# Conditioned linear recurrence, gated linear attention and product-key expert block

A Trainium2 kernel in raw Bass, and a series of changes to it. Each change is traced through the code, then its result is given.

The kernel runs three stages in turn: `conditioning_and_lru`, `gated_linear_attention` and `peer_block`. Each stage gives the sync, Pool, scalar, tensor and vector engines a queue of their own, and the queues are ordered by counting semaphores. The first stage normalises and scales the input into `raw`, splits it into a high part `hh` and a low part `hl`, and projects these with weights that Pool splits into `wh` and `wl`. The second stage loops over four heads and eight chunks, taking projections through `ps_a` and `ps_b`, scores through `ps_s`, and values from `V`. The third stage builds key products in `Wk`, scores and selects experts, gathers their rows with Pool's indirect DMAs, and accumulates in `ps_acc`.

## The inputs

The reference program's inputs, by name, type and shape:

~~~text
x: float32 [1, 1024, 1024]
c: float32 [1, 1024]
w_ada: float32 [1, 1024, 6144]
b_ada: float32 [1, 6144]
norm_pre_mix: float32 [1, 1024]
norm_post_mix: float32 [1, 1024]
w_in: float32 [1, 1024, 7184]
w_alpha: float32 [1, 16, 512]
b_alpha: float32 [1, 512]
gla_norm: float32 [1, 1024]
conv_w: float32 [1, 4, 1024]
conv_b: float32 [1, 1024]
lru_w_a: float32 [1, 8, 128, 128]
lru_b_a: float32 [1, 8, 128]
lru_w_x: float32 [1, 8, 128, 128]
lru_b_x: float32 [1, 8, 128]
lru_lambda: float32 [1, 1024]
w_out: float32 [1, 1024, 1024]
norm_pre_ffn: float32 [1, 1024]
norm_post_ffn: float32 [1, 1024]
peer_w_query: float32 [1, 1024, 2048]
peer_sub_keys: float32 [1, 8, 2, 128, 128]
peer_u: float32 [1, 16384, 1024]
peer_v: float32 [1, 16384, 1024]
~~~

## The kernel

This version passes the check below. Parts that the changes do not touch are left out, as marked.

~~~python
from contextlib import ExitStack
import concourse.bass as bass
from concourse import mybir
F32 = mybir.dt.float32
F32R = mybir.dt.float32r
U32 = mybir.dt.uint32
ALU = mybir.AluOpType
ACT = mybir.ActivationFunctionType
AX = mybir.AxisListType
P = 128
D = 1024
T = 1024
KC = D // P
TC = T // P
HALF = 512
EPS = 1e-6
HEADS, DK, DV, RANK = 4, 128, 256, 16
TAU = 16.0
LEVELS = 7
NPAR = 8
SCAN_C = 8.0
GELU_A, GELU_B = 0.044715, 0.7978845608028654
MODS = 6
PH, NK, TOPK = 8, 128, 16
SLOTS = PH * TOPK
NEG = -3.0e38
# ... lines 27 to 36 left out
    def end(self, count):
        base, n, per = self.outer.pop()
        assert self.n == per, (self.n, per)
        self.base, self.n = base, n + count * per
# ... lines 41 to 44 left out
def conditioning_and_lru(nc, ctx, keep, a, mod_dram, merged_dram):
    hh, hl, ident = keep["hh"], keep["hl"], keep["ident"]
    Q = 256
    CQ = Q // P
    MOD1 = 2 * D // Q
    with ExitStack() as scope:
        def sb(name, shape, dt=F32):
            return scope.enter_context(nc.sbuf_tensor(name, shape, dt))
        def sem(name):
            return ctx.enter_context(nc.semaphore(name))
        ps_xl, ps_xg, ps_gb, ps_gate = (scope.enter_context(nc.psum_tensor(n, [P, T], F32)) for n in ("ps_xl", "ps_xg", "ps_gb", "ps_gate"))
# ... lines 56 to 103 left out
        def _(sp):
            def load_ada(m, s):
                sp.dma_start(ada[:, s], a["w_ada"][bass.ds(m, 1)].rearrange("o p k c -> p (o k) c")).then_inc(ada_in[s], 16)
                sp.dma_start(ada_bias[:, s], a["b_ada"][bass.ds(m, 1), :].broadcast_to([P, Q])).then_inc(ada_in[s], 16)
            sp.dma_start(cT[:], a["cT"]).then_inc(small_in, 16)
            sp.dma_start(gain[:], a["gain1"]).then_inc(small_in, 16)
            sp.dma_start(par[:], a["lru_par"]).then_inc(small_in, 16)
            sp.dma_start(ident[:], a["ident"]).then_inc(small_in, 16)
            for s in range(2):
                load_ada(s, s)
            with sp.Fori(1, MOD1 // 2) as g:
                for s in range(2):
                    sp.wait_ge(ada_ready, 2 * g + s - 1)
                    sp.wait_ge(mod_out, 2 * g + s - 1)
                    load_ada(2 * g + s, s)
            for i in range(3):
                sp.dma_start(wt[:, i], a["w_lru"][0, i]).then_inc(w_in[i], 16)
            sp.dma_start(wgate[:], a["lru_w"][0]).then_inc(wg_in, 16)
            with sp.Fori(0, KC) as j:
                for s in range(2):
                    sp.wait_ge(ada_ready, MOD1 + 2 * j + s - 1)
                    sp.wait_ge(mod_out, MOD1 + 2 * j + s - 1)
                    load_ada(MOD1 + 2 * j + s, s)
                for i in range(3):
                    sp.wait_ge(w_split, 3 * j + i + 1)
                    sp.dma_start(wt[:, i], a["w_lru"][bass.ds(j + 1, 1), i].rearrange("o p k c -> p (o k) c")).then_inc(w_in[i], 16)
                sp.wait_ge(p_gi, j + 1)
                sp.dma_start(wgate[:], a["lru_w"][bass.ds(j + 1, 1)].rearrange("o p g c -> p (o g) c")).then_inc(wg_in, 16)
            for i in range(3):
                sp.wait_ge(w_in[i], 16 * (KC + 1))
            sp.wait_ge(wg_in, 16 * (KC + 1))
        @block.gpsimd
        def _(pool):
# ... lines 137 to 141 left out
            with pool.Fori(1, TC // 2) as q:
                for s in range(2):
                    pool.wait_ge(x_scaled, 2 * q + s - 1)
                    pool.sem_inc(pool_go, 1)
                    pool.dma_start(xt[:, s], a["x"][bass.ds(2 * q + s, 1)].rearrange("o p d -> (o p) d")).then_inc(x_in[s], 16)
            def split(i, j):
                pool.wait_ge(w_in[i], 16 * (j + 1))
                pool.wait_ge(projected[i], j)
                pool.sem_inc(pool_go, 1)
                g.tensor_copy(wh[:, i], wt[:, i]).then_inc(w_hi, 1)
                pool.wait_ge(w_hi, 3 * j + i + 1)
                g.tensor_tensor(wl[:, i], wt[:, i], wh[:, i], ALU.subtract).then_inc(w_split, 1)
            for i in range(3):
                split(i, 0)
            with pool.Fori(0, KC) as j:
                for i in range(3):
                    if i == 2:
                        for s in range(2):
                            pool.wait_ge(mod_out, MOD1 + 2 * j + s + 1)
                            pool.sem_inc(pool_go, 1)
                            pool.dma_start(mod_dram[:, bass.ds((2 * j + s) * Q, Q)], mod[:, s]).then_inc(mod_stored[s], 16)
                    split(i, j + 1)
                pool.wait_ge(lru_out, j + 1)
                pool.sem_inc(pool_go, 1)
                pool.dma_start(merged_dram[:, bass.ds(j, 1), :].rearrange("p o t -> p (o t)"), lru[:]).then_inc(lru_stored, 16)
            for s in range(2):
                pool.wait_ge(mod_stored[s], 16 * KC)
            pool.wait_ge(lru_stored, 16 * KC)
        @block.scalar
        def _(act):
            S = nc.scalar
            act.wait_ge(small_in, 64)
            S.activation(cact[:], cT[:], ACT.Tanh, scale=0.5).then_inc(c_tanh, 1)
            act.wait_ge(par_abs, 1)
            S.activation(ptmp[:, 1], ptmp[:, 0], ACT.Exp, scale=-1.0).then_inc(par_exp, 1)
            act.wait_ge(consts, 2)
            def turned(c, s):
                act.wait_ge(x_turned, c + 1)
                S.activation(raw[:, :, bass.ds(c * P, P)], (ps_xl, ps_xg)[s][:].rearrange("p (k t) -> p k t", k=KC), ACT.Copy).then_inc(raw_out, 1)
            with act.Fori(0, TC // 2) as q:
                for s in range(2):
# ... lines 183 to 185 left out
                    act.wait_ge(x_rstd, c)
                    S.activation(junk, xt[:, s], ACT.Square, scale=D ** -0.5, accum_out=ss[:, s:s + 1]).then_inc(x_sq, 1)
                    act.wait_ge(x_sq, c + 1)
                    S.activation(ss[:, s:s + 1], ss[:, s:s + 1], ACT.Sqrt, bias=eps[:]).then_inc(x_root, 1)
                    act.wait_ge(x_rstd, c + 1)
                    act.wait_ge(x_turned, c)
                    S.activation(xn, xt[:, s], ACT.Copy, scale=rstd[:, s:s + 1]).then_inc(x_scaled, 1)
                    turned(c, s)
            act.wait_ge(cols_ready, 1)
            act.wait_ge(raw_out, TC)
            for k in range(KC):
                S.activation(hh[:, k], raw[:, k], ACT.Identity, scale=cols[:, KC + k:KC + k + 1], bias=cols[:, k:k + 1]).then_inc(hi_out, 1)
            act.wait_ge(consts, 3)
            act.wait_ge(lo_out, KC)
            with act.Fori(0, KC) as j:
                act.wait_ge(projected[0], j + 1)
                act.wait_ge(xc_ready, j)
                S.activation(xlp[:, 3:3 + T], ps_xl[:], ACT.Copy).then_inc(xl_out, 1)
                act.wait_ge(projected[1], j + 1)
                act.wait_ge(lru_out, j)
                S.activation(xg, ps_xg[:], ACT.Copy).then_inc(xg_out, 1)
                act.wait_ge(pin_ready, j + 1)
                S.activation(tg, pin, ACT.Tanh, scale=GELU_B).then_inc(tg_out, 1)
                act.wait_ge(projected[2], j + 1)
                S.activation(tb, ps_gb[:], ACT.Tanh, scale=0.5).then_inc(tb_out, 1)
                act.wait_ge(p_gr, j + 1)
                act.wait_ge(parj_ready, j + 1)
                S.activation(tr, ps_gate[:], ACT.Tanh, scale=0.5, bias=parj[:, 5:6]).then_inc(tr_out, 1)
                act.wait_ge(p_gi, j + 1)
                S.activation(ti, ps_xl[:], ACT.Tanh, scale=0.5, bias=parj[:, 6:7]).then_inc(ti_out, 1)
                act.wait_ge(nla_ready, j + 1)
                S.activation(av, tr, ACT.Exp, scale=-1.0).then_inc(a_out, 1)
                S.activation(th, tr, ACT.Tanh).then_inc(th_out, 1)
                act.wait_ge(mu2_ready, j + 1)
                S.activation(mu, mu, ACT.Sqrt).then_inc(mu_root, 1)
        @block.tensor
        def _(pe):
            def ada_columns(m, s):
                pe.wait_ge(ada_ready, m + 1)
                nc.tensor.matmul(ada_banks[s], ones[:], ada_sum[:, s], start=True, stop=True).then_inc(ada_done, 1)
            pe.wait_ge(consts, 1)
            pe.wait_ge(small_in, 64)
# ... lines 228 to 266 left out
        def _(dve):
            v = nc.vector
            step = Chain(dve, dve_step)
            SUMS = KC - 1
# ... lines 271 to 277 left out
            def mod_tile(m, s):
                dve.wait_ge(ada_done, m + 1)
                v.tensor_tensor(mod[:, s], ada_banks[s], ada_bias[:, s], ALU.add).then_inc(mod_out, 1)
                dve.wait_ge(mod_out, m + 1)
            dve.wait_ge(small_in, 64)
            lam = par[:].rearrange("p (j q) -> p j q", q=NPAR)[:, :, 7]
            v.scalar_tensor_tensor(ptmp[:, 0], lam, -1.0, lam, ALU.mult, ALU.max).then_inc(par_abs, 1)
# ... lines 285 to 294 left out
                    mod_tile(m, s)
                    step(v.tensor_tensor(diag.rearrange("p (k c) -> p k c", k=CQ), mod[:, s].rearrange("p (k c) -> p k c", k=CQ),
                                         ident[:].unsqueeze(1).broadcast_to([P, CQ, P]), ALU.mult))
                    step(v.tensor_reduce(cols[:, bass.ds(m * CQ, CQ)], diag.rearrange("p (k c) -> p k c", k=CQ), AX.X, ALU.add))
            step.end(MOD1 // 2)
            v.scalar_tensor_tensor(cols[:, KC:], cols[:, KC:], 1.0, gain[:], ALU.add, ALU.mult).then_inc(cols_ready, 1)
            dve.wait_ge(cols_ready, 1)
            for k in range(KC):
                dve.wait_ge(hi_out, k + 1)
                v.tensor_scalar(raw[:, k], raw[:, k], cols[:, KC + k:KC + k + 1], cols[:, k:k + 1], ALU.mult, ALU.add).then_inc(h_out, 1)
                dve.wait_ge(h_out, k + 1)
                v.tensor_tensor(hl[:, k], raw[:, k], hh[:, k], ALU.subtract).then_inc(lo_out, 1)
            dve.wait_ge(par_exp, 1)
            step(v.tensor_scalar(ptmp[:, 2], ptmp[:, 1], 2.0, None, ALU.add))
            step(v.reciprocal(ptmp[:, 3], ptmp[:, 2]))
            step(v.tensor_tensor(ptmp[:, 2], ptmp[:, 1], ptmp[:, 3], ALU.mult))
            step(v.tensor_tensor(ptmp[:, 3], ptmp[:, 2], ptmp[:, 2], ALU.mult))
            step(v.tensor_scalar(ptmp[:, 4], ptmp[:, 3], 1.0 / 17, None, ALU.mult))
            for m in (15, 13, 11, 9, 7, 5, 3):
                step(v.scalar_tensor_tensor(ptmp[:, 4], ptmp[:, 4], 1.0 / m, ptmp[:, 3], ALU.add, ALU.mult))
            step(v.scalar_tensor_tensor(ptmp[:, 4], ptmp[:, 4], 1.0, ptmp[:, 2], ALU.add, ALU.mult))
            step(v.tensor_scalar(ptmp[:, 0], lam, -0.5 * SCAN_C, 0.0, ALU.mult, ALU.max))
            step(v.scalar_tensor_tensor(lam, ptmp[:, 4], SCAN_C, ptmp[:, 0], ALU.mult, ALU.add))
            halves = par[:].rearrange("p (j q) -> p j q", q=NPAR)[:, :, 5:7]
            step(v.tensor_scalar(halves, halves, 0.5, None, ALU.mult))
            dve.wait_ge(lo_out, KC)
            v.memset(xlp[:, 0:3], 0.0).then_inc(consts, 1)
            with dve.Fori(0, KC) as j:
                step.loop(j, 2 * SUMS + 3 + 1 + 4 + 3)
                v.tensor_copy(parj[:], par[:, bass.ds(j * NPAR, NPAR)]).then_inc(parj_ready, 1)
                dve.wait_ge(xl_out, j + 1)
                dve.wait_ge(parj_ready, j + 1)
# ... lines 327 to 357 left out
def gated_linear_attention(nc, ctx, keep, a, merged_dram):
    hh, hl, ident = keep["hh"], keep["hl"], keep["ident"]
    TILES = 8
    NL = LEVELS + 1
    with ExitStack() as scope:
        def sb(name, shape, dt=F32):
            return scope.enter_context(nc.sbuf_tensor(name, shape, dt))
        def sem(name):
            return ctx.enter_context(nc.semaphore(name))
        ps_a = scope.enter_context(nc.psum_tensor("ps_a", [P, T], F32))
        ps_b = scope.enter_context(nc.psum_tensor("ps_b", [P, T], F32))
        ps_s = scope.enter_context(nc.psum_tensor("ps_s", [P, NL * P], F32))
        ps_o = scope.enter_context(nc.psum_tensor("ps_o", [P, HALF], F32))
        ps_t = scope.enter_context(nc.psum_tensor("ps_t", [P, HALF], F32))
# ... lines 372 to 384 left out
        V = sb("V", [P, TC, DV])
        oT = sb("oT", [P, 2, T])
        zl, cum = oT[:, 0], oT[:, 1]
        X = sb("X", [P, LEVELS, T])
# ... lines 389 to 394 left out
        S = sb("S", [P, 2, P])
# ... lines 396 to 428 left out
        def _(sp):
            sp.dma_start(w_al, a["w_al"]).then_inc(al_in, 16)
            sp.dma_start(masks[:], a["masks"]).then_inc(small_in, 16)
            sp.dma_start(hpar[:], a["head_par"]).then_inc(small_in, 16)
            def load_tile(n, s):
                sp.dma_start(wt[:, s], a["w_head"][bass.ds(n, 1)].rearrange("o p k c -> p (o k) c")).then_inc(wt_in[s], 16)
            def mix_at(h):
                return merged_dram[:, bass.ds(2 * h, 2), :]
            for s in range(2):
                load_tile(s, s)
            sp.dma_start(w_alpha[:], a["w_alpha"][0]).then_inc(wal_in, 16)
            sp.dma_start(mix[:], mix_at(0)).then_inc(mix_in, 16)
            def head(h, last):
                for i in range(2, TILES if last else TILES + 2):
                    sp.wait_ge(w_split, TILES * h + i - 1)
                    load_tile(TILES * h + i, i % 2)
                    if i == 3 and not last:
                        sp.wait_ge(z_done, h + 1)
                        sp.dma_start(w_alpha[:], a["w_alpha"][bass.ds(h + 1, 1)].rearrange("o r c -> (o r) c")).then_inc(wal_in, 16)
                sp.wait_ge(head_out, h + 1)
                sp.dma_start(mix_at(h), mix[:]).then_inc(merged_out, 16)
                sp.wait_ge(merged_out, 16 * (h + 1))
                if not last:
                    sp.dma_start(mix[:], mix_at(h + 1)).then_inc(mix_in, 16)
            with sp.Fori(0, HEADS - 1) as h:
                head(h, False)
            head(HEADS - 1, True)
        @block.gpsimd
        def _(pool):
            nc.gpsimd.memset(eps[:], EPS).then_inc(const, 1)
            g = nc.gpsimd
            g.memset(ones[:], 1.0).then_inc(const, 1)
            pool.wait_ge(al_in, 16)
            g.tensor_copy(w_alh[:], w_al).then_inc(al_hi, 1)
            pool.wait_ge(al_hi, 1)
            g.tensor_tensor(w_all[:], w_al, w_alh[:], ALU.subtract).then_inc(al_split, 1)
            def split(h, i):
                n = TILES * h + i
                pool.wait_ge(wt_in[i % 2], 16 * (TILES // 2 * h + i // 2 + 1))
                pool.sem_inc(pool_go, 1)
                g.tensor_copy(wh[:, i % 4], wt[:, i % 2]).then_inc(w_hi, 1)
                pool.wait_ge(w_hi, n + 1)
                g.tensor_tensor(wl[:, i % 4], wt[:, i % 2], wh[:, i % 4], ALU.subtract).then_inc(w_split, 1)
            def gate_tiles(h):
                for i, (used, count) in enumerate(((q_done, 1), (k_done, 1), (v_done, 2), (v_done, 2))):
                    pool.wait_ge(used, count * (h + 1))
                    split(h, 4 + i)
            for i in range(4):
                split(0, i)
            with pool.Fori(0, HEADS - 1) as h:
                gate_tiles(h)
                for i in range(4):
                    pool.wait_ge(rg_done, TC * h + 2 * (i + 1))
                    split(h + 1, i)
            gate_tiles(HEADS - 1)
        @block.scalar
        def _(act):
            act.wait_ge(const, 1)
            act.wait_ge(al_done, 1)
            nc.scalar.activation(alow[:], ps_a[0:RANK, :], ACT.Copy).then_inc(al_out, 1)
            with act.Fori(0, HEADS) as h:
                act.wait_ge(z_done, h + 1)
                act.wait_ge(hp_ready, h + 1)
                act.wait_ge(head_out, h)
                nc.scalar.activation(zl, ps_a[:], ACT.Abs, bias=hp[:, 0:1]).then_inc(z_abs, 1)
                act.wait_ge(z_abs, 2 * h + 1)
                nc.scalar.activation(zl, zl, ACT.Exp, scale=-1.0).then_inc(z_abs, 1)
                act.wait_ge(z_abs, 2 * h + 2)
                nc.scalar.activation(zl, zl, ACT.Ln, bias=1.0).then_inc(l_out, 1)
                act.wait_ge(q_done, h + 1)
                act.wait_ge(s_done, TC * h)
                nc.scalar.activation(q[:], ps_b[:], ACT.Copy, scale=DK ** -0.5).then_inc(q_out, 1)
                act.wait_ge(k_done, h + 1)
                nc.scalar.activation(k[:], ps_a[:], ACT.Copy).then_inc(k_out, 1)
                for n in range(LEVELS):
                    half = P >> (n + 1)
                    pairs = X[:, n].rearrange("p (b w t) -> p b w t", w=2, t=half)
                    act.wait_ge(diff_ready, NL * h + n + 1)
                    nc.scalar.activation(pairs[:, :, 0], pairs[:, :, 0], ACT.Exp, scale=-1.0 / TAU)
                    nc.scalar.activation(pairs[:, :, 1], pairs[:, :, 1], ACT.Exp, scale=1.0 / TAU).then_inc(exp_out, 1)
                act.wait_ge(diff_ready, NL * h + NL)
                nc.scalar.activation(kd[:], kd[:], ACT.Exp, scale=-1.0 / TAU).then_inc(exp_out, 1)
                nc.scalar.activation(qe[:], cum, ACT.Exp, scale=1.0 / TAU).then_inc(exp_out, 1)
                nc.scalar.activation(elast[:], cum.rearrange("p (c t) -> p c t", t=P)[:, :, P - 1], ACT.Exp, scale=1.0 / TAU).then_inc(exp_out, 1)
                act.wait_ge(up_done, TC * h)
                for i, bank in enumerate((ps_b, ps_a)):
                    act.wait_ge(v_done, 2 * h + i + 1)
                    nc.scalar.activation(V[:, i * 4:(i + 1) * 4].rearrange("p c d -> p (c d)"), bank[:], ACT.Copy).then_inc(v_out, 1)
                def gate_half(u):
                    i, s = u // 2, u % 2
                    bank = ps_b[:, s * HALF:(s + 1) * HALF]
                    act.wait_ge(rg_done, TC * h + u + 1)
                    if i < 2:
                        nc.scalar.activation(gate[:, i, s * HALF:(s + 1) * HALF], bank, ACT.Copy).then_inc(r_raw, 1)
                    if u >= 2:
                        act.wait_ge(gate_step, TC * h + u - 1)
                    nc.scalar.activation(tnh[:, s], bank, ACT.Tanh, scale=0.5).then_inc(rg_out, 1)
                for i, bank in enumerate((ps_t, ps_o)):
                    act.wait_ge(kt_done, 2 * h + i + 1)
                    nc.scalar.activation(kdT[:, 4 * i:4 * i + 4].rearrange("p c d -> p (c d)"), bank[:], ACT.Copy).then_inc(kt_out, 1)
                def turned_out(c):
                    act.wait_ge(ot_done, TC * h + c + 1)
                    nc.scalar.activation(oT[:, :, c * P:(c + 1) * P], ps_t[:, 0:2 * P].rearrange("p (v t) -> p v t", v=2), ACT.Copy).then_inc(ot_out, 1)
                for c in range(TC):
                    gate_half(c)
                    n = TC * h + c
                    o = o_banks[c % 2]
                    act.wait_ge(o_done, n + 1)
                    nc.scalar.activation(junk[:], o, ACT.Square, scale=DV ** -0.5, accum_out=ss[:, c:c + 1]).then_inc(o_sq, 1)
                    act.wait_ge(o_sq, n + 1)
                    nc.scalar.activation(ss[:, c:c + 1], ss[:, c:c + 1], ACT.Sqrt, bias=eps[:]).then_inc(o_root, 1)
                    act.wait_ge(o_rstd, n + 1)
                    if c >= 2:
                        act.wait_ge(ot_done, n - 1)
                    nc.scalar.activation(on[:, c % 2], o, ACT.Copy, scale=rstd[:, c:c + 1]).then_inc(on_out, 1)
                    if c >= 1:
                        turned_out(c - 1)
                turned_out(TC - 1)
        @block.tensor
        def _(pe):
# ... lines 549 to 557 left out
            with pe.Fori(0, HEADS) as h:
# ... lines 559 to 579 left out
                def gate_half(u):
                    pe.wait_ge(w_split, TILES * h + 4 + u // 2 + 1)
                    if u < 2:
                        pe.wait_ge(v_out, 2 * h + 1)
                    else:
                        pe.wait_ge(rg_out, TC * h + u - 1)
                    project(ps_b, wh[:, u // 2], wl[:, u // 2], [u % 2]).then_inc(rg_done, 1)
                def scores(c):
                    cols = slice(c * P, (c + 1) * P)
                    bank = ps_s
                    if c >= 1:
                        pe.wait_ge(s_masked, TC * h + c)
                    if c == 0:
                        pe.wait_ge(x_ready, (LEVELS + 2) * (h + 1))
                    for n in range(LEVELS):
                        nc.tensor.matmul(bank[:, n * P:(n + 1) * P], X[:, n, cols], X[:, n, cols], start=True, stop=True)
                    nc.tensor.matmul(bank[:, LEVELS * P:], k[:, cols], q[:, cols], start=True, stop=True).then_inc(s_done, 1)
                def turn(c):
                    pe.wait_ge(on_out, TC * h + c + 1)
# ... lines 599 to 608 left out
                for c in range(TC):
                    if c + 1 < TC:
                        scores(c + 1)
                    n = TC * h + c
                    bank = o_banks[c % 2]
                    pe.wait_ge(s_ready, n + 1)
                    if c >= 2:
                        pe.wait_ge(on_out, n - 1)
                    if c == 0:
                        pe.wait_ge(v_out, 2 * h + 2)
                    last = nc.tensor.matmul(bank, S[:, c % 2], V[:, c], start=True, stop=(c == 0))
                    if c == 0:
                        last.then_inc(o_done, 1)
                    else:
                        pe.wait_ge(state_out, n)
                        nc.tensor.matmul(bank, qe[:, c * P:(c + 1) * P], state[:], start=False, stop=True).then_inc(o_done, 1)
                    pe.wait_ge(kt_out, 2 * h + 2)
                    pe.wait_ge(state_out, n)
                    nc.tensor.matmul(ps_o[:, 0:DV], kdT[:, c], V[:, c], start=True, stop=True).then_inc(up_done, 1)
                    if c >= 1:
                        turn(c - 1)
# ... lines 630 to 633 left out
        def _(dve):
            v = nc.vector
            step = Chain(dve, dve_step)
            dve.wait_ge(small_in, 32)
            dve.wait_ge(const, 2)
            with dve.Fori(0, HEADS) as h:
                step.loop(h, 2 + 4)
                v.tensor_copy(hp[:], hpar[:, bass.ds(h * 3, 3)]).then_inc(hp_ready, 1)
                dve.wait_ge(hp_ready, h + 1)
                dve.wait_ge(z_done, h + 1)
                dve.wait_ge(z_abs, 2 * h + 1)
                v.tensor_scalar(cum, ps_a[:], hp[:, 0:1], 0.0, ALU.add, ALU.min).then_inc(z_min, 1)
                dve.wait_ge(z_min, h + 1)
                dve.wait_ge(l_out, h + 1)
# ... lines 648 to 673 left out
                def gate_half(u):
                    part = gate[:, u // 2 % 2, u % 2 * HALF:(u % 2 + 1) * HALF]
                    dve.wait_ge(rg_out, TC * h + u + 1)
                    dve.wait_ge(r_raw, 4 * h + min(u + 1, 4))
                    if u >= 4:
                        dve.wait_ge(gate_step, TC * h + u - 3)
                    v.scalar_tensor_tensor(part, tnh[:, u % 2], 1.0, part, ALU.add, ALU.mult).then_inc(gate_step, 1)
# ... lines 681 to 713 left out
def peer_block(nc, ctx, keep, a, mod_dram, merged_dram, out):
    ident = keep["ident"]
    R = 8
    GROUPS = TOPK // R
    VR = ND = 4
    with ExitStack() as scope:
        def sb(name, shape, dt=F32):
            return scope.enter_context(nc.sbuf_tensor(name, shape, dt))
        def sem(name):
            return ctx.enter_context(nc.semaphore(name))
        def psum(name, cols):
            return scope.enter_context(nc.psum_tensor(name, [P, cols], F32))
# ... lines 726 to 755 left out
        gel = sb("gel", [P, R])
        coef = sb("coef", [P, GROUPS, R])
        eps = sb("eps3", [P, 1])
        ss = sb("ss3", [P, 3])
        rstd = sb("rstd3", [P, 3])
        const, small_in = sem("consts3"), sem("small_in3")
        wout_in = [sem("wout_in0"), sem("wout_in1")]
        wq_in = [sem("wq_in0"), sem("wq_in1")]
        wk_done, wk_out = sem("wk_done"), sem("wk_out")
        mod_ready = sem("mod_ready")
        x_in, m_in = sem("x_in3"), sem("m_in")
        y_done, y_sq, y_root, y_rstd, y_used = sem("y_done"), sem("y_sq"), sem("y_root"), sem("y_rstd"), sem("y_used")
        x2_ready, h2_ready, h2_turned, h2T_out, h2_copied = sem("x2_ready"), sem("h2_ready"), sem("h2_turned"), sem("h2T_out"), sem("h2_copied")
# ... lines 769 to 773 left out
        u_used, v_used = sem("u_used"), sem("v_used")
        gel_ready, tanh_out, coef_ready, diag_out = sem("gel_ready"), sem("tanh_out"), sem("coef_ready"), sem("diag_out")
        acc_done, acc_out, f_root, f_rstd, f_ready, out_done = (sem(n) for n in ("acc_done", "acc_out", "f_root", "f_rstd", "f_ready", "out_done"))
        dve_step, dve_go = sem("dve_step3"), sem("dve_go3")
        block = scope.enter_context(nc.Block())
        half = lambda s: slice(s * HALF, (s + 1) * HALF)
        wk_banks = (ps_h, ps_acc)
        def group_at(G):
            return bass.ds(G % (2 * SLOTS // R) * R, R)
        @block.sync
        def _(sp):
            def load_keys(g, s):
                sp.dma_start(vr[:, s], a["wqT"][g].rearrange("o p d -> (o p) d")).then_inc(wq_in[s], 16)
                sp.dma_start(vr[:, 2 + s, 0:NK], a["keysT"][g].rearrange("o p d -> (o p) d")).then_inc(wq_in[s], 16)
            def merged_tile(t):
                sp.dma_start(mT[:], merged_dram[:, :, bass.ds(t * P, P)]).then_inc(m_in, 16)
            def x_tile(t):
                sp.dma_start(x2n[:], a["x"][bass.ds(t, 1)].rearrange("o p d -> (o p) d")).then_inc(x_in, 16)
            def store_tile(t):
                sp.wait_ge(f_ready, t + 1)
                sp.dma_start(out[bass.ds(t, 1)].rearrange("o p d -> (o p) d"), yf[:]).then_inc(out_done, 16)
            for s in range(2):
                load_keys(slice(s, s + 1), s)
            merged_tile(0)
            for s in range(2):
                sp.dma_start(w_out[:, :, s * HALF:(s + 1) * HALF], a["w_out"][:, :, s * HALF:(s + 1) * HALF]).then_inc(wout_in[s], 16)
            x_tile(0)
            sp.dma_start(mod[:], mod_dram).then_inc(small_in, 16)
            for i, n in enumerate(("gain_post_mix", "gain_pre_ffn", "gain_post_ffn")):
                sp.dma_start(ur[:, 2 + i], a[n].broadcast_to([P, D])).then_inc(small_in, 16)
            with sp.Fori(0, PH - 1) as g:
                for s in range(2):
                    sp.wait_ge(wk_done, 2 * g + s + 1)
                    load_keys(bass.ds(2 * g + s + 2, 1), s)
            sp.wait_ge(y_done, 2)
            merged_tile(1)
# ... lines 810 to 821 left out
        def _(pool):
            nc.gpsimd.memset(eps[:], EPS).then_inc(const, 1)
            nc.gpsimd.memset(zero[:], 0.0).then_inc(const, 1)
            nc.gpsimd.iota(iota[:], [[1, TOPK]], base=0, channel_multiplier=0, allow_small_or_imprecise_dtypes=True).then_inc(const, 1)
            def copy_indices(G, par, to, copied):
                pool.sem_inc(pool_go, 1)
                nc.gpsimd.tensor_copy(to[:, par], idx[:, group_at(G)]).then_inc(copied, 1)
                pool.wait_ge(copied, G + 1)
            def gather_u(G, par, r, first=False):
                if not first:
                    pool.wait_ge(u_used, R * (G - 1) + r + 1)
                pool.sem_inc(pool_go, 1)
                pool.indirect_dma_start(ur[:, r], None, a["u"], bass.IndirectOffsetOnAxis(ap=uidx[:, par, r:r + 1], axis=0)).then_inc(u_in[r], 16)
            def gather_v(G, par, r):
                pool.wait_ge(v_used, R * G + r + 1)
                pool.sem_inc(pool_go, 1)
                pool.indirect_dma_start(vr[:, r % VR], None, a["v"], bass.IndirectOffsetOnAxis(ap=vidx[:, par, r:r + 1], axis=0)).then_inc(v_in[r % VR], 16)
            def both(G, par):
                copy_indices(G + 1, 1 - par, uidx, ucopy)
                copy_indices(G, par, vidx, vcopy)
                for r in range(R):
                    gather_u(G + 1, 1 - par, r)
                    gather_v(G, par, r)
            pool.wait_ge(mod_ready, 1)
            pool.wait_ge(sel_ready, 1)
            copy_indices(0, 0, uidx, ucopy)
            for r in range(R):
                gather_u(0, 0, r, first=True)
            pool.wait_ge(wk_done, 2 * PH)
            with pool.Fori(0, TC * PH - 1) as H:
                both(2 * H, 0)
                pool.wait_ge(sel_ready, H + 2)
                both(2 * H + 1, 1)
            last = 2 * TC * PH - 1
            both(last - 1, 0)
# ... lines 857 to 860 left out
        def _(act):
            S = nc.scalar
            act.wait_ge(const, 3)
            act.sem_inc(diag_out, R)
            def tile_norms(t, stored):
                act.wait_ge(y_done, 2 * t + 2)
                if stored is not None:
                    act.wait_ge(out_done, 16 * stored)
                junk = yf[:]
                S.activation(junk, ps_y[:], ACT.Square, scale=D ** -0.5, accum_out=ss[:, 0:1]).then_inc(y_sq, 1)
                act.wait_ge(y_sq, 2 * t + 1)
                S.activation(ss[:, 0:1], ss[:, 0:1], ACT.Sqrt, bias=eps[:]).then_inc(y_root, 1)
                act.wait_ge(x2_ready, t + 1)
                S.activation(junk, x2n[:], ACT.Square, scale=D ** -0.5, accum_out=ss[:, 1:2]).then_inc(y_sq, 1)
                act.wait_ge(y_sq, 2 * t + 2)
                S.activation(ss[:, 1:2], ss[:, 1:2], ACT.Sqrt, bias=eps[:]).then_inc(y_root, 1)
            def tile_turned(t):
                act.wait_ge(h2_turned, t + 1)
                S.activation(h2T[:].rearrange("p k t -> p (k t)"), ps_h[:], ACT.Copy).then_inc(h2T_out, 1)
            def select_gates(n):
                act.wait_ge(negm_ready, n + 1)
                S.activation(ex[:], best[:], ACT.Exp, bias=negm[:], accum_out=esum[:]).then_inc(ex_out, 1)
            def experts(G, par):
                act.wait_ge(gel_ready, G + 1)
                S.activation(gel[:], gel[:], ACT.Tanh, scale=GELU_B).then_inc(tanh_out, 1)
                act.wait_ge(coef_ready, G + 1)
                for r in range(R):
                    act.wait_ge(v_used, R * G + r + 1)
                    S.activation(diag[:, r % ND], ident[:], ACT.Copy, scale=coef[:, par, r:r + 1]).then_inc(diag_out, 1)
            def finish(t):
                act.wait_ge(acc_done, t + 1)
                act.wait_ge(out_done, 16 * t)
                S.activation(yf[:], ps_acc[:], ACT.Square, scale=D ** -0.5, accum_out=ss[:, 2:3]).then_inc(f_root, 1)
                act.wait_ge(f_root, 2 * t + 1)
                S.activation(yf[:], ps_acc[:], ACT.Copy).then_inc(acc_out, 1)
                S.activation(ss[:, 2:3], ss[:, 2:3], ACT.Sqrt, bias=eps[:]).then_inc(f_root, 1)
            def take_tile(t):
                act.wait_ge(h2_ready, t + 1)
                act.wait_ge(f_ready, t)
                S.activation(x2c[:], x2n[:], ACT.Copy)
                act.wait_ge(u_used, SLOTS * t)
                S.activation(h2c[:], h2n[:], ACT.Copy).then_inc(h2_copied, 1)
            def head(H, select=True):
                for s in range(GROUPS):
                    experts(GROUPS * H + s, s)
                if select:
                    select_gates(H + 2)
            def keys_out(g):
                for s in range(2):
                    act.wait_ge(wk_done, 2 * g + s + 1)
                    S.activation(Wk[:, :, bass.ds((2 * g + s) * NK, NK)], wk_banks[s][:].rearrange("p (k n) -> p k n", k=KC), ACT.Copy).then_inc(wk_out, 1)
            keys_out(0)
            tile_norms(0, None)
            tile_turned(0)
            keys_out(1)
            take_tile(0)
            with act.Fori(2, 4) as g:
                keys_out(g)
            select_gates(0)
            with act.Fori(4, PH) as g:
                keys_out(g)
            select_gates(1)
            with act.Fori(0, TC - 1) as t:
                with act.Fori(0, 2) as h:
                    head(PH * t + h)
                tile_norms(t + 1, t)
                with act.Fori(2, PH - 2) as h:
                    head(PH * t + h)
# ... lines 929 to 939 left out
        def _(pe):
            pe.sem_inc(v_used, VR)
            def tile_half(t, s):
                pe.wait_ge(m_in, 16 * (t + 1))
                pe.wait_ge(y_used, t)
                for k in range(KC):
                    last = nc.tensor.matmul(ps_y[:, bass.ds(s * HALF, HALF)], mT[:, k], w_out[:, k, bass.ds(s * HALF, HALF)], start=(k == 0), stop=(k == KC - 1))
                last.then_inc(y_done, 1)
            def tile_turn(t):
                pe.wait_ge(h2_ready, t + 1)
                pe.wait_ge(h2T_out, t)
                for k in range(KC):
                    last = nc.tensor.transpose(ps_h[:, k * P:(k + 1) * P], h2n[:, k * P:(k + 1) * P], ident[:])
                last.then_inc(h2_turned, 1)
            def scores(n, t, h):
                pe.wait_ge(h2T_out, t + 1)
                pe.wait_ge(sc_used, n)
                for k in range(KC):
                    last = nc.tensor.matmul(ps_sc[:, 0:2 * NK], h2T[:, k], Wk[:, k, bass.ds(h * 2 * NK, 2 * NK)], start=(k == 0), stop=(k == KC - 1))
                last.then_inc(sc_done, 1)
            def edge(start):
                for s in range(2):
                    last = nc.tensor.matmul(ps_acc[:, half(s)], zero[:], zero[:, 0:1].broadcast_to([P, HALF]), start=start, stop=not start, skip_group_check=True)
                return last
            def experts(G):
                for r in range(R):
                    pe.wait_ge(diag_out, R * (G + 1) + r + 1)
                    pe.wait_ge(v_in[r % VR], 16 * (R // VR * G + r // VR + 1))
                    for s in range(2):
                        last = nc.tensor.matmul(ps_acc[:, half(s)], diag[:, r % ND], vr[:, r % VR, half(s)], start=False, stop=False, skip_group_check=True)
                    last.then_inc(v_used, 1)
            def head(H):
                for s in range(GROUPS):
                    experts(GROUPS * H + s)
            pe.wait_ge(const, 3)
            def keys(g, wait=True):
                for s in range(2):
                    pe.wait_ge(wq_in[s], 32 * (g + 1))
                    if wait:
                        pe.wait_ge(wk_out, 2 * g + s - 1)
                    for k in range(KC):
                        last = nc.tensor.matmul(wk_banks[s][:, k * P:(k + 1) * P], vr[:, s, k * P:(k + 1) * P], vr[:, 2 + s, 0:NK], start=True, stop=True)
                    last.then_inc(wk_done, 1)
            keys(0, wait=False)
            for s in range(2):
                pe.wait_ge(wout_in[s], 16)
                tile_half(0, s)
            pe.wait_ge(wk_out, 2)
            tile_turn(0)
            scores(0, 0, 0)
            pe.wait_ge(h2T_out, 1)
            keys(1)
            pe.wait_ge(wk_out, 4)
            scores(1, 0, 1)
            with pe.Fori(2, PH) as g:
                keys(g)
            pe.wait_ge(wk_out, 2 * PH)
            with pe.Fori(0, TC - 1) as t:
                pe.wait_ge(acc_out, t)
                edge(True)
                with pe.Fori(0, 2) as h:
                    scores(PH * t + h + 2, t, h + 2)
                    tile_half(t + 1, h)
# ... lines 1003 to 1007 left out
                with pe.Fori(PH - 2, PH) as h:
                    scores(PH * t + h + 2, t + 1, h - (PH - 2))
                    head(PH * t + h)
                edge(False).then_inc(acc_done, 1)
            pe.wait_ge(acc_out, TC - 1)
            edge(True)
# ... lines 1014 to 1016 left out
            for H in range(PH * TC - 2, PH * TC):
                head(H)
            edge(False).then_inc(acc_done, 1)
        @block.vector
        def _(dve):
# ... lines 1022 to 1030 left out
            def tile_norms(t):
                dve.wait_ge(y_root, 2 * t + 1)
                v.reciprocal(rstd[:, 0:1], ss[:, 0:1]).then_inc(y_rstd, 1)
                dve.wait_ge(y_rstd, 2 * t + 1)
                dve.wait_ge(h2_copied, t)
                v.scalar_tensor_tensor(h2n[:], ps_y[:], rstd[:, 0:1], g1, ALU.mult, ALU.mult).then_inc(y_used, 1)
                dve.wait_ge(y_used, t + 1)
                dve.wait_ge(x_in, 16 * (t + 1))
                v.tensor_tensor(x2n[:], x2n[:], h2n[:], ALU.add).then_inc(x2_ready, 1)
                dve.wait_ge(x2_ready, t + 1)
                dve.wait_ge(y_root, 2 * t + 2)
                v.reciprocal(rstd[:, 1:2], ss[:, 1:2]).then_inc(y_rstd, 1)
                dve.wait_ge(y_rstd, 2 * t + 2)
                step(v.scalar_tensor_tensor(h2n[:], x2n[:], rstd[:, 1:2], scale2, ALU.mult, ALU.mult))
                v.tensor_tensor(h2n[:], h2n[:], shift2, ALU.add).then_inc(h2_ready, 1)
            SELECT_STEPS = 8 + 1 + 4 + 10
            def alone():
                dve.sem_inc(dve_go, 1)
# ... lines 1049 to 1087 left out
            def experts(G, par):
                for r in range(R):
                    dve.wait_ge(u_in[r], 16 * (G + 1))
                    last = v.scalar_tensor_tensor(ur[:, r], ur[:, r], 1.0, h2c[:], ALU.mult, ALU.mult, accum_out=dots[:, r:r + 1])
                    last.then_inc(u_used, 1)
                dve.wait_ge(u_used, R * (G + 1))
                step(v.scalar_tensor_tensor(gel[:], dots[:], GELU_A, dots[:], ALU.mult, ALU.mult))
                v.scalar_tensor_tensor(gel[:], gel[:], 1.0, dots[:], ALU.add, ALU.mult).then_inc(gel_ready, 1)
                dve.wait_ge(tanh_out, G + 1)
                step(v.scalar_tensor_tensor(gel[:], gel[:], 1.0, dots[:], ALU.add, ALU.mult))
                dve.wait_ge(diag_out, R * G)
                v.tensor_tensor(coef[:, par], gel[:], gates[:, group_at(G)], ALU.mult).then_inc(coef_ready, 1)
# ... lines 1100 to 1106 left out
            HEAD_STEPS = 2 * GROUPS + SELECT_STEPS
            def head(H):
                experts(GROUPS * H, 0)
                select_sides(H + 2)
                experts(GROUPS * H + 1, 1)
                select_pairs(H + 2)
# ... lines 1113 to 1139 left out
def build(nc, a, out):
    with ExitStack() as ctx:
        merged_dram = nc.dram_tensor("merged_scratch", (P, KC, T), F32, kind="Internal").ap()
        mod_dram = nc.dram_tensor("mod_scratch", (P, 4 * D), F32, kind="Internal").ap()
        keep = {"ident": ctx.enter_context(nc.sbuf_tensor("ident", [P, P], F32)),
                "pool_go": ctx.enter_context(nc.semaphore("pool_go"))}
        with nc.sbuf_tensor("hh", [P, KC, T], F32R) as hh, nc.sbuf_tensor("hl", [P, KC, T], F32R) as hl:
# ... lines 1147 to 1188 left out
def kernel(**inputs):
# ... lines 1190 to 1194 left out
    a = {k[3:]: nc.dram_tensor(k, v.shape, mybir.dt.from_np(v.dtype), kind="ExternalInput").ap() for k, v in arrays.items()}
    out = nc.dram_tensor("out_y", (TC, P, D), F32, kind="ExternalOutput").ap()
# ... lines 1197 to 1200 left out
~~~

## The check

Each version is built for the chip and then run in the instruction-level simulator with its race detector on. The run must end, and the outputs must be finite and agree with the reference within bounds. A version can fail by a data race (a PSUM bank conflict among them), a semaphore race, a deadlock, NaN or inf, wrong values, a read of memory that it has not written, or a refusal by the build. The simulator fills memory that was never written with NaN and refuses most reads of bytes that still belong to an earlier tile.

## Change 1, to the kernel above

~~~diff
--- before.py
+++ after.py
@@ -759,7 +759,7 @@
         ss = sb("ss3", [P, 3])
         rstd = sb("rstd3", [P, 3])
         const, small_in = sem("consts3"), sem("small_in3")
-        wout_in = [sem("wout_in0"), sem("wout_in1")]
+        wout_in = sem("wout_in")
         wq_in = [sem("wq_in0"), sem("wq_in1")]
         wk_done, wk_out = sem("wk_done"), sem("wk_out")
         mod_ready = sem("mod_ready")
@@ -777,11 +777,13 @@
         dve_step, dve_go = sem("dve_step3"), sem("dve_go3")
         block = scope.enter_context(nc.Block())
         half = lambda s: slice(s * HALF, (s + 1) * HALF)
-        wk_banks = (ps_h, ps_acc)
         def group_at(G):
             return bass.ds(G % (2 * SLOTS // R) * R, R)
         @block.sync
         def _(sp):
+            sp.dma_start(mod[:], mod_dram).then_inc(small_in, 16)
+            for i, n in enumerate(("gain_post_mix", "gain_pre_ffn", "gain_post_ffn")):
+                sp.dma_start(ur[:, 2 + i], a[n].broadcast_to([P, D])).then_inc(small_in, 16)
             def load_keys(g, s):
                 sp.dma_start(vr[:, s], a["wqT"][g].rearrange("o p d -> (o p) d")).then_inc(wq_in[s], 16)
                 sp.dma_start(vr[:, 2 + s, 0:NK], a["keysT"][g].rearrange("o p d -> (o p) d")).then_inc(wq_in[s], 16)
@@ -792,15 +794,11 @@
             def store_tile(t):
                 sp.wait_ge(f_ready, t + 1)
                 sp.dma_start(out[bass.ds(t, 1)].rearrange("o p d -> (o p) d"), yf[:]).then_inc(out_done, 16)
+            merged_tile(0)
+            sp.dma_start(w_out[:], a["w_out"]).then_inc(wout_in, 16)
+            x_tile(0)
             for s in range(2):
                 load_keys(slice(s, s + 1), s)
-            merged_tile(0)
-            for s in range(2):
-                sp.dma_start(w_out[:, :, s * HALF:(s + 1) * HALF], a["w_out"][:, :, s * HALF:(s + 1) * HALF]).then_inc(wout_in[s], 16)
-            x_tile(0)
-            sp.dma_start(mod[:], mod_dram).then_inc(small_in, 16)
-            for i, n in enumerate(("gain_post_mix", "gain_pre_ffn", "gain_post_ffn")):
-                sp.dma_start(ur[:, 2 + i], a[n].broadcast_to([P, D])).then_inc(small_in, 16)
             with sp.Fori(0, PH - 1) as g:
                 for s in range(2):
                     sp.wait_ge(wk_done, 2 * g + s + 1)
@@ -843,11 +841,11 @@
                     gather_u(G + 1, 1 - par, r)
                     gather_v(G, par, r)
             pool.wait_ge(mod_ready, 1)
+            pool.wait_ge(wk_done, 2 * PH)
             pool.wait_ge(sel_ready, 1)
             copy_indices(0, 0, uidx, ucopy)
             for r in range(R):
                 gather_u(0, 0, r, first=True)
-            pool.wait_ge(wk_done, 2 * PH)
             with pool.Fori(0, TC * PH - 1) as H:
                 both(2 * H, 0)
                 pool.wait_ge(sel_ready, H + 2)
@@ -905,21 +903,14 @@
                     experts(GROUPS * H + s, s)
                 if select:
                     select_gates(H + 2)
-            def keys_out(g):
-                for s in range(2):
-                    act.wait_ge(wk_done, 2 * g + s + 1)
-                    S.activation(Wk[:, :, bass.ds((2 * g + s) * NK, NK)], wk_banks[s][:].rearrange("p (k n) -> p k n", k=KC), ACT.Copy).then_inc(wk_out, 1)
-            keys_out(0)
             tile_norms(0, None)
+            with act.Fori(0, 2 * PH) as g:
+                act.wait_ge(wk_done, g + 1)
+                S.activation(Wk[:, :, bass.ds(g * NK, NK)], ps_h[:].rearrange("p (k n) -> p k n", k=KC), ACT.Copy).then_inc(wk_out, 1)
             tile_turned(0)
-            keys_out(1)
             take_tile(0)
-            with act.Fori(2, 4) as g:
-                keys_out(g)
-            select_gates(0)
-            with act.Fori(4, PH) as g:
-                keys_out(g)
-            select_gates(1)
+            for n in range(2):
+                select_gates(n)
             with act.Fori(0, TC - 1) as t:
                 with act.Fori(0, 2) as h:
                     head(PH * t + h)
@@ -972,28 +963,20 @@
                 for s in range(GROUPS):
                     experts(GROUPS * H + s)
             pe.wait_ge(const, 3)
-            def keys(g, wait=True):
+            pe.wait_ge(wout_in, 16)
+            for s in range(2):
+                tile_half(0, s)
+            with pe.Fori(0, PH) as g:
                 for s in range(2):
                     pe.wait_ge(wq_in[s], 32 * (g + 1))
-                    if wait:
-                        pe.wait_ge(wk_out, 2 * g + s - 1)
+                    pe.wait_ge(wk_out, 2 * g + s)
                     for k in range(KC):
-                        last = nc.tensor.matmul(wk_banks[s][:, k * P:(k + 1) * P], vr[:, s, k * P:(k + 1) * P], vr[:, 2 + s, 0:NK], start=True, stop=True)
+                        last = nc.tensor.matmul(ps_h[:, k * P:(k + 1) * P], vr[:, s, k * P:(k + 1) * P], vr[:, 2 + s, 0:NK], start=True, stop=True)
                     last.then_inc(wk_done, 1)
-            keys(0, wait=False)
-            for s in range(2):
-                pe.wait_ge(wout_in[s], 16)
-                tile_half(0, s)
-            pe.wait_ge(wk_out, 2)
+            pe.wait_ge(wk_out, 2 * PH)
             tile_turn(0)
-            scores(0, 0, 0)
-            pe.wait_ge(h2T_out, 1)
-            keys(1)
-            pe.wait_ge(wk_out, 4)
-            scores(1, 0, 1)
-            with pe.Fori(2, PH) as g:
-                keys(g)
-            pe.wait_ge(wk_out, 2 * PH)
+            for h in range(2):
+                scores(h, 0, h)
             with pe.Fori(0, TC - 1) as t:
                 pe.wait_ge(acc_out, t)
                 edge(True)
~~~

The change runs all key projections through `ps_h` after the first output tile, loads `w_out` in one DMA, reorders the opening loads, and moves Pool's `wk_done` wait ahead of the first gathers. Two things are to be checked: whether each refill of `ps_h` waits for the `Wk` copy before it, and whether the new startup orders of the queues contain no circular wait.

The tensor loop writes 8 × 128 = 1024 columns, all of `ps_h`, per fill. Fill m = `2 * g + s` waits for `wk_out` at m, so m copies are complete, and its last matmul makes `wk_done` m + 1. The scalar loop waits for that count, copies `ps_h` into `Wk` and makes `wk_out` m + 1. Fill and copy alternate sixteen times, and `pe.wait_ge(wk_out, 2 * PH)` holds `tile_turn(0)`, the next writer of `ps_h`, until the last copy.

The sync queue issues its opening loads without a wait, so `wout_in`, `m_in` and `x_in` reach 16. `tile_half(0, s)` then runs twice and makes `y_done` 2. `tile_norms(0, None)` needs `x2_ready`, for which the vector queue's `tile_norms` waits on `y_root`, `x_in` and `h2_copied` at 0. The scalar queue thus enters its copy loop. Key reloads wait only for the `wk_done` of their slot's earlier fill. `tile_turn(0)`, `h2T_out` and the scores follow the sixteen fills, so `wk_done` reaches 16 without any gather, and the startup holds no circle.

Verdict: it passes the check.

Result: the version passed the check.

## Change 2, on top of change 1

~~~diff
--- before.py
+++ after.py
@@ -153,6 +153,9 @@
                 g.tensor_tensor(wl[:, i], wt[:, i], wh[:, i], ALU.subtract).then_inc(w_split, 1)
             for i in range(3):
                 split(i, 0)
+            for k in range(KC):
+                pool.wait_ge(h_out, k + 1)
+                g.tensor_copy(hh[:, k], raw[:, k]).then_inc(hi_out, 1)
             with pool.Fori(0, KC) as j:
                 for i in range(3):
                     if i == 2:
@@ -194,7 +197,7 @@
             act.wait_ge(cols_ready, 1)
             act.wait_ge(raw_out, TC)
             for k in range(KC):
-                S.activation(hh[:, k], raw[:, k], ACT.Identity, scale=cols[:, KC + k:KC + k + 1], bias=cols[:, k:k + 1]).then_inc(hi_out, 1)
+                S.activation(raw[:, k], raw[:, k], ACT.Identity, scale=cols[:, KC + k:KC + k + 1], bias=cols[:, k:k + 1]).then_inc(h_out, 1)
             act.wait_ge(consts, 3)
             act.wait_ge(lo_out, KC)
             with act.Fori(0, KC) as j:
@@ -298,12 +301,6 @@
                     step(v.tensor_reduce(cols[:, bass.ds(m * CQ, CQ)], diag.rearrange("p (k c) -> p k c", k=CQ), AX.X, ALU.add))
             step.end(MOD1 // 2)
             v.scalar_tensor_tensor(cols[:, KC:], cols[:, KC:], 1.0, gain[:], ALU.add, ALU.mult).then_inc(cols_ready, 1)
-            dve.wait_ge(cols_ready, 1)
-            for k in range(KC):
-                dve.wait_ge(hi_out, k + 1)
-                v.tensor_scalar(raw[:, k], raw[:, k], cols[:, KC + k:KC + k + 1], cols[:, k:k + 1], ALU.mult, ALU.add).then_inc(h_out, 1)
-                dve.wait_ge(h_out, k + 1)
-                v.tensor_tensor(hl[:, k], raw[:, k], hh[:, k], ALU.subtract).then_inc(lo_out, 1)
             dve.wait_ge(par_exp, 1)
             step(v.tensor_scalar(ptmp[:, 2], ptmp[:, 1], 2.0, None, ALU.add))
             step(v.reciprocal(ptmp[:, 3], ptmp[:, 2]))
@@ -317,6 +314,9 @@
             step(v.scalar_tensor_tensor(lam, ptmp[:, 4], SCAN_C, ptmp[:, 0], ALU.mult, ALU.add))
             halves = par[:].rearrange("p (j q) -> p j q", q=NPAR)[:, :, 5:7]
             step(v.tensor_scalar(halves, halves, 0.5, None, ALU.mult))
+            for k in range(KC):
+                dve.wait_ge(hi_out, k + 1)
+                v.tensor_tensor(hl[:, k], raw[:, k], hh[:, k], ALU.subtract).then_inc(lo_out, 1)
             dve.wait_ge(lo_out, KC)
             v.memset(xlp[:, 0:3], 0.0).then_inc(consts, 1)
             with dve.Fori(0, KC) as j:
@@ -500,6 +500,10 @@
                 nc.scalar.activation(q[:], ps_b[:], ACT.Copy, scale=DK ** -0.5).then_inc(q_out, 1)
                 act.wait_ge(k_done, h + 1)
                 nc.scalar.activation(k[:], ps_a[:], ACT.Copy).then_inc(k_out, 1)
+                act.wait_ge(up_done, TC * h)
+                for i, bank in enumerate((ps_b, ps_a)):
+                    act.wait_ge(v_done, 2 * h + i + 1)
+                    nc.scalar.activation(V[:, i * 4:(i + 1) * 4].rearrange("p c d -> p (c d)"), bank[:], ACT.Copy).then_inc(v_out, 1)
                 for n in range(LEVELS):
                     half = P >> (n + 1)
                     pairs = X[:, n].rearrange("p (b w t) -> p b w t", w=2, t=half)
@@ -510,10 +514,6 @@
                 nc.scalar.activation(kd[:], kd[:], ACT.Exp, scale=-1.0 / TAU).then_inc(exp_out, 1)
                 nc.scalar.activation(qe[:], cum, ACT.Exp, scale=1.0 / TAU).then_inc(exp_out, 1)
                 nc.scalar.activation(elast[:], cum.rearrange("p (c t) -> p c t", t=P)[:, :, P - 1], ACT.Exp, scale=1.0 / TAU).then_inc(exp_out, 1)
-                act.wait_ge(up_done, TC * h)
-                for i, bank in enumerate((ps_b, ps_a)):
-                    act.wait_ge(v_done, 2 * h + i + 1)
-                    nc.scalar.activation(V[:, i * 4:(i + 1) * 4].rearrange("p c d -> p (c d)"), bank[:], ACT.Copy).then_inc(v_out, 1)
                 def gate_half(u):
                     i, s = u // 2, u % 2
                     bank = ps_b[:, s * HALF:(s + 1) * HALF]
@@ -614,7 +614,7 @@
                     pe.wait_ge(s_ready, n + 1)
                     if c >= 2:
                         pe.wait_ge(on_out, n - 1)
-                    if c == 0:
+                    if c == 1:
                         pe.wait_ge(v_out, 2 * h + 2)
                     last = nc.tensor.matmul(bank, S[:, c % 2], V[:, c], start=True, stop=(c == 0))
                     if c == 0:
~~~

The change has the scalar engine scale `raw` in place, Pool copy it to `hh` and the vector engine form `hl` later; it also copies `V` before the exponentials and moves a `v_out` wait to chunk 1. Two things are to be checked: whether `h_out` and `hi_out` order every access to `raw` and `hh`, and whether `V[:, 0]` is complete when chunk 0 reads it.

The scalar loop now rewrites `raw[:, k]` in place, after `cols_ready` and `raw_out` at `TC`, and increments `h_out`. Pool waits for `h_out` at `k + 1`, copies `raw[:, k]` to `hh[:, k]` and increments `hi_out`. The vector queue waits for `hi_out` at `k + 1` before it reads both and writes `hl[:, k]`. Each semaphore has one producer making 8 increments, so every count names its block. `lo_out` at `KC` stands behind eight subtractions, and each of those behind its Pool copy and scalar write.

In attention both `V` copies wait for `up_done` at `TC * h`, so the previous heads' eight updates each have read `V`. The copies precede the in-place exponentials of `X` on the scalar queue, which the Trainium skill's PSUM page calls strict FIFO. `scores(0)` reads all seven levels of `X` behind `x_ready` at `(LEVELS + 2) * (h + 1)`, 9 in head 0, a count that must stand behind those exponentials, since the scores read their results. The tensor queue passes it before chunk 0, so `V[:, 0]` is complete and `ps_a` and `ps_b` have been read. The chunk-1 wait is already met.

Verdict: it passes the check.

Result: the version passed the check.

## Change 3, to the kernel above

~~~diff
--- before.py
+++ after.py
@@ -905,21 +905,14 @@
                     experts(GROUPS * H + s, s)
                 if select:
                     select_gates(H + 2)
-            def keys_out(g):
-                for s in range(2):
-                    act.wait_ge(wk_done, 2 * g + s + 1)
-                    S.activation(Wk[:, :, bass.ds((2 * g + s) * NK, NK)], wk_banks[s][:].rearrange("p (k n) -> p k n", k=KC), ACT.Copy).then_inc(wk_out, 1)
-            keys_out(0)
             tile_norms(0, None)
+            with act.Fori(0, 2 * PH) as g:
+                act.wait_ge(wk_done, g + 1)
+                S.activation(Wk[:, :, bass.ds(g * NK, NK)], ps_h[:].rearrange("p (k n) -> p k n", k=KC), ACT.Copy).then_inc(wk_out, 1)
             tile_turned(0)
-            keys_out(1)
             take_tile(0)
-            with act.Fori(2, 4) as g:
-                keys_out(g)
-            select_gates(0)
-            with act.Fori(4, PH) as g:
-                keys_out(g)
-            select_gates(1)
+            for n in range(2):
+                select_gates(n)
             with act.Fori(0, TC - 1) as t:
                 with act.Fori(0, 2) as h:
                     head(PH * t + h)
~~~

The change replaces the scalar queue's `keys_out` calls with one loop after `tile_norms(0, None)` that copies all `2 * PH` key blocks from `ps_h` into `Wk`, and runs both `select_gates` calls after `take_tile(0)`. Two things are to be checked: whether each copy reads the bank that `keys` filled, and whether the waits on `wk_done` and `h2T_out` can all be met in this order.

`keys` fills `wk_banks[s]`, which is `ps_h` for even blocks and `ps_acc` for odd ones. The new scalar loop reads `ps_h` on all sixteen trips. Trip 1 copies block 0's product into `Wk` columns 128 to 255, and block 1 stays uncopied in `ps_acc`. That would give wrong scores, but the queues stop before any output is stored.

The tensor queue runs `keys(0, wait=False)`, which leaves `wk_done` at 2, and then both halves of the output tile. The scalar queue passes `tile_norms(0, None)`; trips 0 and 1 ask for `wk_done` at 1 and 2, both already met, and bring `wk_out` to 2, and trip 2 waits for `wk_done` at 3. The tensor queue passes `pe.wait_ge(wk_out, 2)`, runs `tile_turn(0)`, and in `scores(0, 0, 0)` waits for `h2T_out` at 1. That increment is in `tile_turned(0)`, behind the scalar loop's fourteen remaining trips. The third `wk_done` is in `keys(1)`, behind `scores(0, 0, 0)`. Each queue holds the increment the other needs, and the sync queue's next key load also waits for `wk_done` at 3.

Verdict: it deadlocks.

Result: the version deadlocked.

~~~text
DeadlockException: Deadlock detected!
simulate(): machine quiescent with 5 timeline(s) still parked — deadlock:
  Core 0: PE waits for ACT, ACT waits for PE.
  The program has branches, so an instruction said to be still to come may never run.
  Core 0: PE is stuck at I-3650 (EventSemaphore, just before kernel.py:951): h2T_out (Sem221) is 0 and must be >= 1. ACT I-3079 (Activation, kernel.py:879) would add 1, but comes 4 instructions after I-6122, where ACT is stuck; 1 more instruction would add to it.
  Core 0: ACT is stuck at I-6122 (FusedRegOps, just before kernel.py:911): wk_done (Sem208) is 2 and must be >= 3. PE I-3669 (Matmult, kernel.py:974) would add 1, but comes 17 instructions after I-3650, where PE is stuck; 3 more instructions would add to it.
[cut]
~~~
